# A change to a kernel

A Trainium2 kernel in Tile for eight cores. Each change is traced through the code before it is run; then its result is given, and at the end why.

## The inputs

From the reference program:

~~~python
D_MODEL = 2048
BATCH = 1
SEQ = 256
DEPTH = 2
MIX_WIDTH = D_MODEL
MLSTM_WIDTH = MIX_WIDTH // 2
MLSTM_HEADS = 4
MLSTM_DV = MLSTM_WIDTH // MLSTM_HEADS
MLSTM_DK = MLSTM_DV // 2
MLSTM_CHUNK = 64
POOL_WIDTH = MIX_WIDTH - MLSTM_WIDTH
POOL_WINDOWS = (2, 4, 8, 16)
POOL_GROUP = POOL_WIDTH // len(POOL_WINDOWS)
EVEN_SIZES = (MLSTM_HEADS * MLSTM_DK, MLSTM_HEADS * MLSTM_DK, MLSTM_WIDTH, MLSTM_WIDTH, MLSTM_HEADS, MLSTM_HEADS, POOL_WIDTH)
EVEN_IN = sum(EVEN_SIZES)
GLA_HEADS = 4
GLA_DK_TOTAL = D_MODEL // 2
GLA_DV_TOTAL = D_MODEL
GLA_DK = GLA_DK_TOTAL // GLA_HEADS
GLA_DV = GLA_DV_TOTAL // GLA_HEADS
GLA_GATE_RANK = 16
GLA_TAU = 16.0
GLA_CHUNK = 32
ODD_SIZES = (GLA_DK_TOTAL, GLA_DK_TOTAL, GLA_DV_TOTAL, GLA_DV_TOTAL, GLA_GATE_RANK)
ODD_IN = sum(ODD_SIZES)
PEER_KEYS = 128
PEER_EXPERTS = PEER_KEYS * PEER_KEYS
PEER_HEADS = 8
PEER_QDIM = 256
PEER_HALF = PEER_QDIM // 2
PEER_TOPK = 16
PEER_BLOCK = 128
N_EVEN = (DEPTH + 1) // 2
N_ODD = DEPTH // 2
def setup_float32(seed: int = 0) -> dict:
    key = jax.random.key(0)
    ks = jax.random.split(key, 21)
    f32 = jnp.float32
    def nrm(k, shape, std):
        return jax.random.normal(k, shape, f32) * std
    def gain(k, shape):
        return 1.0 + 0.02 * jax.random.normal(k, shape, f32)
    return {
        'x': jax.random.normal(ks[0], (BATCH, SEQ, D_MODEL), f32),
        'e_norm': gain(ks[1], (N_EVEN, D_MODEL)),
        'e_w_in': nrm(ks[2], (N_EVEN, D_MODEL, EVEN_IN), D_MODEL ** -0.5),
        'e_b_igate': nrm(ks[3], (N_EVEN, MLSTM_HEADS), 0.1),
        'e_b_fgate': 3.0 + nrm(ks[4], (N_EVEN, MLSTM_HEADS), 0.5),
        'e_head_gain': gain(ks[5], (N_EVEN, MLSTM_WIDTH)),
        'e_w_pool': nrm(ks[6], (N_EVEN, len(POOL_WINDOWS), POOL_GROUP, POOL_GROUP), POOL_GROUP ** -0.5),
        'e_pool_scale': gain(ks[7], (N_EVEN, POOL_WIDTH)),
        'e_w_out': nrm(ks[8], (N_EVEN, MIX_WIDTH, D_MODEL), MIX_WIDTH ** -0.5),
        'o_norm': gain(ks[9], (N_ODD, D_MODEL)),
        'o_w_in': nrm(ks[10], (N_ODD, D_MODEL, ODD_IN), D_MODEL ** -0.5),
        'o_w_gate': nrm(ks[11], (N_ODD, GLA_GATE_RANK, GLA_DK_TOTAL), GLA_GATE_RANK ** -0.5),
        'o_b_gate': nrm(ks[12], (N_ODD, GLA_DK_TOTAL), 0.1),
        'o_head_gain': gain(ks[13], (N_ODD, GLA_DV_TOTAL)),
        'o_w_out': nrm(ks[14], (N_ODD, GLA_DV_TOTAL, D_MODEL), GLA_DV_TOTAL ** -0.5),
        'f_norm': gain(ks[15], (DEPTH, D_MODEL)),
        'f_w_q': nrm(ks[16], (DEPTH, D_MODEL, PEER_HEADS * PEER_QDIM), D_MODEL ** -0.5),
        'f_sub_keys': nrm(ks[17], (DEPTH, PEER_HEADS, 2, PEER_KEYS, PEER_HALF), PEER_HALF ** -0.5),
        'f_u': nrm(ks[18], (DEPTH, PEER_EXPERTS, D_MODEL), D_MODEL ** -0.5),
        'f_v': nrm(ks[19], (DEPTH, PEER_EXPERTS, D_MODEL), PEER_HEADS ** -0.5),
        'final_norm': gain(ks[20], (D_MODEL,)),
    }
def setup_float32(seed=0):
    import zlib
    import numpy as np
    out = dict(_drawn_inputs(seed))
    spreads = {}
    factors = {'e_b_igate': 200.0, 'o_head_gain': 28.488, 'final_norm': 23.652}
    for name, (base, spread) in spreads.items():
        noise = np.random.default_rng([zlib.crc32(name.encode()), seed]).standard_normal(out[name].shape)
        drawn = base * np.exp(spread * noise) if base else spread * noise
        out[name] = jnp.asarray(drawn.astype(out[name].dtype))
    for name, factor in factors.items():
        out[name] = (out[name] * factor).astype(out[name].dtype)
    return out
def setup_inputs():
    return {k: jnp.asarray(v).astype(jnp.bfloat16) for k, v in setup_float32(0).items()}
~~~

## The kernel

This version passes the check below. Parts that the changes do not touch are left out, as marked.

~~~python
import numpy as np
import ml_dtypes
from contextlib import ExitStack
import concourse.bass as bass
import concourse.tile as tile
from concourse import mybir
from concourse.kernels.custom_comms.mesh import (
    tile_mesh_allgather_device,
    tile_mesh_alltoall_device,
)
F32 = mybir.dt.float32
BF = mybir.dt.bfloat16
HF = mybir.dt.float16
I32 = mybir.dt.int32
U8 = mybir.dt.uint8
ALU = mybir.AluOpType
AF = mybir.ActivationFunctionType
AX = mybir.AxisListType
RG = [list(range(8))]
EPS = 1e-6
CA, CB, HB = "core_a", "core_b", "hbm"
ALL = (CA, CB, HB)
HD = (CA, CB)
# ... lines 24 to 43 left out
def bc(ap, axis, n):
    a = ap.unsqueeze(axis)
    shape = list(a.shape)
    shape[axis] = n
    return a.broadcast_to(shape)
def kernel(tc, ins, outs):
    nc = tc.nc
    V, S, G, T = nc.vector, nc.scalar, nc.gpsimd, nc.tensor
    pid = nc.partition_id()
    hd = pid // 2
    hf = pid % 2
    es = ExitStack()
    def inl(name, arr, dt=np.float32):
        return nc.inline_tensor(np.ascontiguousarray(arr).astype(dt), name=name)
    with es:
        const = es.enter_context(tc.tile_pool(name="const", bufs=1))
        sm = es.enter_context(tc.tile_pool(name="sm", bufs=1))
        act = es.enter_context(tc.tile_pool(name="act", bufs=5))
        wb = es.enter_context(tc.tile_pool(name="wb", bufs=7))
        utp = es.enter_context(tc.tile_pool(name="utp", bufs=11))
        rawp = es.enter_context(tc.tile_pool(name="rawp", bufs=4))
        wk = es.enter_context(tc.tile_pool(name="wk", bufs=2))
        PS = bass.MemoryType.PSUM
        acc = es.enter_context(tc.tile_pool(name="acc", bufs=4, space=PS))
        tpp = es.enter_context(tc.tile_pool(name="tpp", bufs=2, space=PS))
        ms = es.enter_context(tc.tile_pool(name="ms", bufs=2, space=PS))
        def acc_t(dt=F32):
            return acc.tile([128, 512 if dt == F32 else 1024], dt, tag="acc", name="acc")
        def tp_t(dt=BF):
            return tpp.tile([128, 1024], dt, tag="tp", name="tp")
        def ms_t(dt=F32):
            return ms.tile([128, 512 if dt == F32 else 1024], dt, tag="ms", name="ms")
        t2p = es.enter_context(tc.tile_pool(name="t2p", bufs=6))
        xcp = es.enter_context(tc.tile_pool(name="xcp", bufs=2))
        class Carve:
            def __init__(self, name):
                self.t = act_t(name)
                self.o = 0
            def __call__(self, shape, dt):
                n = 1
                for d in shape[1:]:
# ... lines 85 to 96 left out
        def t2_t(name, shape):
            t = t2p.tile([128, 512], F32, tag="t2", name=name)
            n = 1
            for d in shape[1:]:
                n *= d
            a = t[: shape[0], :n]
            if len(shape) == 3:
                a = a.rearrange("p (a b) -> p a b", a=shape[1])
            if len(shape) == 4:
                a = a.rearrange("p (a b c) -> p a b c", a=shape[1], b=shape[2])
            return a
        def act_t(name):
            return act.tile([128, 4128], BF, tag="act", name=name)
        S.preload_act_table_set("natural_log_exp_and_others")
        def ln_set():
            tc.keep_in_program_order(S.preload_act_table_set("natural_log_exp_and_others"))
        def w8_t(name, cols):
            return wb.tile([128, 4096], BF, tag="wb", name=name)[:, : 16 * cols].rearrange("p (k c) -> p k c", k=16)
        bf16 = ml_dtypes.bfloat16
        eye = np.eye(128, dtype=np.float32)
        identb = const.tile([128, 128], BF, name="identb")
        identh = const.tile([128, 128], HF, name="identh")
        identf = const.tile([128, 128], F32, name="identf")
        onesf = const.tile([128, 128], F32, name="onesf")
        onesb = const.tile([128, 8], BF, name="onesb")
        eps_t = const.tile([128, 1], F32, name="eps_t")
        one_t = const.tile([128, 1], F32, name="one_t")
        iotab = const.tile([128, 16], BF, name="iotab")
        iotaw = const.tile([128, 128, 8], BF, name="iotaw")
        iota7 = const.tile([128, 128], I32, name="iota7")
        iota8 = const.tile([128, 256], I32, name="iota8")
        maskneg = const.tile([128, 256], F32, name="maskneg")
        mask64 = const.tile([128, 128], U8, name="mask64")
        bpool = const.tile([128, 2, 256], BF, name="bpool")
        sel = const.tile([128, 16], F32, name="sel")
# ... lines 132 to 136 left out
        e_g = const.tile([128, 16], BF, name="e_g")
# ... lines 138 to 151 left out
        wpool = const.tile([128, 2, 128], BF, name="wpool")
# ... lines 153 to 155 left out
        ones256 = const.tile([128, 256], F32, name="ones256")
# ... lines 157 to 164 left out
        bif = const.tile([128, 2], BF, name="bif")
# ... lines 166 to 181 left out
        colb = const.tile([128, 14], BF, name="colb")
        colf = const.tile([128, 14], F32, name="colf")
        ncol = [0]
        def col_load(ap1d, n):
            o = ncol[0]
            ncol[0] += n
            G.dma_start(colb[:, o : o + n], ap1d.rearrange("(n p) -> p n", p=128))
            return colf[:, o : o + n]
        gain_e = col_load(ins["e_head_gain"][0], 1)
        pscale = col_load(ins["e_pool_scale"][0], 1)
        g_f0 = col_load(ins["f_norm"][0], 2)
        g_f1 = col_load(ins["f_norm"][1], 2)
        g_o = col_load(ins["o_norm"][0], 2)
# ... lines 195 to 198 left out
        wgate_b = const.tile([16, 256], BF, name="wgate_b")
        wgate = const.tile([16, 256], F32, name="wgate")
        G.dma_start(wgate_b[:], ins["o_w_gate"][0])
        G.tensor_copy(wgate[:], wgate_b[:])
        G.dma_start(iotab[:], inl("c_iotab", np.tile(np.arange(16), (128, 1)), bf16)[:])
        G.dma_start(iotaw[:], inl("c_iotaw", np.tile(np.repeat(np.arange(128), 8).reshape(1, 128, 8), (128, 1, 1)), bf16)[:])
        G.dma_start(iota7[:], inl("c_iota7", np.tile(np.arange(128), (128, 1)), np.int32)[:])
        G.dma_start(iota8[:], inl("c_iota8", np.tile(ar, (128, 1)), np.int32)[:])
# ... lines 207 to 209 left out
        def rsqrt_cols(dst, src, n):
            lt = wk.tile([128, src.shape[1]], F32, tag="lnt%d" % src.shape[1], name="lnt")
            S.activation(lt[:], src, AF.Ln, bias=eps_t[:], scale=1.0 / n)
            S.activation(dst, lt[:], AF.Exp, scale=-0.5)
        def row_bcast(rs, dt, name):
            ps = ms_t()
            for j in range(2):
                dg = wk.tile([128, 128], F32, tag="dg", name="dg")
                V.tensor_scalar(dg[:], identf[:], rs[:, j : j + 1], None, ALU.mult)
                T.matmul(ps[:, j * 128 : j * 128 + 128], onesf[:], dg[:], start=True, stop=True)
            rb = sm.tile([128, 256], dt, tag="rb%d" % (dt == F32), name=name + "_rb")
            S.copy(rb[:], ps[:, :256])
            return rb
        class UT:
            def __init__(self, L):
                self.ud = ins["f_u"][L].rearrange("(b p) d -> p b d", p=128)
                self.n = 0
                self.raw = {}
                self.uts = []
            def load(self, b):
                if b < 16 and b not in self.raw:
                    self.raw[b] = rawp.tile([128, 2048], BF, tag="raw", name="raw")
                    nc.sync.dma_start(self.raw[b][:], self.ud[:, b, :])
            def fill(self, n, eng="VS"):
                for _ in range(n):
                    if self.n >= 32:
                        return
                    b, q = divmod(self.n, 2)
                    if q == 0:
                        self.load(b)
                        self.uts.append(utp.tile([128, 16, 128], BF, tag="ut", name="ut"))
                    raw, ut = self.raw[b], self.uts[b]
                    tp = tp_t()
                    for kk in range(8):
                        k = q * 8 + kk
                        ins_ = T.transpose(tp[:, kk * 128 : kk * 128 + 128], raw[:, k * 128 : k * 128 + 128], identb[:])
                        if kk == 0:
                            tc.keep_in_program_order(ins_)
                    dst = ut[:, q * 8 : q * 8 + 8, :].rearrange("p k e -> p (k e)")
                    if eng[self.n % len(eng)] == "S":
                        S.copy(dst, tp[:])
                    else:
                        V.tensor_copy(dst, tp[:])
                    self.n += 1
                    if q == 1:
                        self.load(b + 4)
        def peer_w(L):
            wq = w8_t("p%dwq" % L, 256)
            nc.sync.dma_start(wq, ins["f_w_q"][L].rearrange("(k p) f -> p k f", p=128))
            kb = sm.tile([128, 2, 128], BF, tag="kb", name="kb")
            nc.sync.dma_start(kb[:], ins["f_sub_keys"][L, 0].rearrange("s n c -> n s c"))
            return wq, kb
        def peer_k(pw):
            wq, kb = pw
            kT = sm.tile([128, 2, 128], F32, tag="kT", name="kT")
            tp = ms_t(BF)
            for p in range(2):
                i_ = T.transpose(tp[:, p * 128 : p * 128 + 128], kb[:, p, :], identb[:])
                if p == 0:
                    tc.keep_in_program_order(i_)
            V.tensor_copy(kT[:], tp[:, :256].rearrange("p (s n) -> p s n", s=2))
            return wq, kT
        ut0 = UT(0)
        ut1 = UT(1)
        hT = act_t("hT")[:, :4096].bitcast(HF).rearrange("p (k t) -> p k t", k=16)
        for k4 in range(4):
            tp = tp_t()
# ... lines 277 to 286 left out
        ssx = sm.tile([128, 2], F32, name="ssx")
        junkx = rawp.tile([128, 2048], BF, tag="raw", name="junkx")
        for j in range(2):
            S.activation(junkx[:], xsb[:, j, :], AF.Square, accum_out=ssx[:, j : j + 1])
        junk = sm.tile([128, 512], BF, name="junk")
        rsx = sm.tile([128, 2], F32, name="rsx")
        rsqrt_cols(rsx[:], ssx[:], 2048)
        nrsx = sm.tile([128, 2], F32, name="nrsx")
        V.tensor_scalar(nrsx[:], rsx[:], -1.0, None, ALU.mult)
        rbx = row_bcast(rsx, F32, "x")
        def out_w(wsrc, name):
            wo = w8_t(name, 256)
            nc.sync.dma_start(wo, wsrc)
            return wo
        wo_e = out_w(ins["e_w_out"][0].rearrange("(k p) f -> p k f", p=128), "eo_w")
        pw0 = peer_w(0)
        for b in range(4):
            ut0.load(b)
        ec = Carve("ec")
        sig = ec([128, 2, 128], F32)
        gif = sm.tile([128, 4], F32, name="gif")
        gj = sm.tile([128, 8], F32, name="gj")
        zBs = []
        for j in range(2):
# ... lines 311 to 314 left out
            V.scalar_tensor_tensor(gj[:], zB[:, 128:136], rsx[:, j : j + 1], sel[:, 8:16], ALU.mult, ALU.mult, accum_out=gif[:, 2 + j : 3 + j])
            V.tensor_scalar(sig[:, j, :], zB[:, 0:128], nrsx[:, j : j + 1], 44.0, ALU.mult, ALU.min)
        V.tensor_scalar(gif[:, 0:2], gif[:, 0:2], bif[:, 0:1], None, ALU.add)
        V.tensor_scalar(gif[:, 2:4], gif[:, 2:4], bif[:, 1:2], None, ALU.add)
        xres = xcp.tile([128, 2, 256], F32, tag="xc", name="xres")
        vaug = ec([128, 2, 257], HF)
        V.memset(vaug[:, :, 256:257], 1.0)
        pin = ec([128, 2, 256], HF)
        qkT = ec([128, 2, 256], HF)
        def even_qk():
            for m in range(2):
                ps = acc_t()
                for k in range(16):
                    T.matmul(ps[:, :256], wqk[:, k, m * 128 : m * 128 + 128], hT[:, k, :], start=k == 0, stop=k == 15)
                V.scalar_tensor_tensor(qkT[:, m, :], ps[:, :256], 1.0 if m == 0 else 128.0**-0.5, rbx[:], ALU.mult, ALU.mult)
        def even_v():
            for j in range(2):
                zA = acc_t()
                for k in range(16):
                    T.matmul(zA[:, :256], hT[:, k, j * 128 : j * 128 + 128], wzv[:, k, :], start=k == 0, stop=k == 15)
                S.activation(vaug[:, j, 0:256], zA[:, 0:256], AF.Copy, scale=rsx[:, j : j + 1])
        def even_p():
            for j in range(2):
                zA = acc_t()
                for k in range(16):
                    T.matmul(zA[:, :256], hT[:, k, j * 128 : j * 128 + 128], wzp[:, k, :], start=k == 0, stop=k == 15)
                V.tensor_scalar(pin[:, j, :], zA[:, 0:256], rsx[:, j : j + 1], None, ALU.mult)
# ... lines 342 to 351 left out
        S.activation(lg, ab, AF.Exp, scale=-1.0)
        S.activation(lg, lg, AF.Ln, bias=one_t[0:1, :])
        V.scalar_tensor_tensor(lf, fr, 0.0, lg, ALU.min, ALU.subtract)
        V.tensor_tensor_scan(br, ones256[0:1, :], lf, 0.0, ALU.mult, ALU.add)
        V.tensor_tensor(ar_, ir, br, ALU.subtract)
        V.tensor_tensor_scan(Mr, ones256[0:1, :], ar_, 0.0, ALU.mult, ALU.max)
        V.tensor_tensor(em, br, Mr, ALU.add)
        S.activation(em, em, AF.Exp, scale=-1.0)
        cps = ms_t()
        for j in range(2):
            T.matmul(cps[:, j : j + 1], ar_[:, j * 128 : j * 128 + 128], one_t[0:1, :], start=True, stop=True)
            T.matmul(cps[:, 2 + j : 3 + j], em[:, j * 128 : j * 128 + 128], one_t[0:1, :], start=True, stop=True)
        cols = sm.tile([128, 4], F32, name="cols")
        V.tensor_copy(cols[:], cps[:, 0:4])
        mps = ms_t()
        T.matmul(mps[:, 0:256], onesf[0:1, :], Mr, start=True, stop=True)
        negM = ec([128, 256], F32)
        S.activation(negM, mps[:, 0:256], AF.Copy, scale=-1.0)
        S.activation(sig, sig, AF.Exp)
        S.activation(sig, sig, AF.Ln, bias=one_t[:])
        S.activation(sig, sig, AF.Exp, scale=-1.0)
        even_v()
        ut0.fill(2)
        SD = []
        for s in range(2):
            n = 256 - 128 * s
            dm = ec([128, n], F32)
            V.scalar_tensor_tensor(dm, negM[:, 128 * s :], cols[:, s : s + 1], maskneg[:, :n], ALU.add, ALU.min)
            S.activation(dm, dm, AF.Exp)
            ps = acc_t()
            T.matmul(ps[:, :n], qkT[:, 1, s * 128 : s * 128 + 128], qkT[:, 0, s * 128 :], start=True, stop=True)
            sd = wk.tile([128, n], HF, tag="sd%d" % s, name="sd")
            V.tensor_tensor(sd[:], ps[:, :n], dm, ALU.mult)
            SD.append(sd)
        even_p()
        ut0.fill(2)
        ybuf = sm.tile([128, 516], BF, tag="pay", name="ybuf")[:, :512].bitcast(HF)
        hm = ec([128, 2, 128], HF)
        st = sm.tile([128, 2, 4], F32, name="st")
        for j in range(2):
            ps = acc_t()
            T.matmul(ps[:, :257], SD[0][:, j * 128 : j * 128 + 128], vaug[:, 0, :], start=True, stop=j == 0)
            if j:
                T.matmul(ps[:, :257], SD[1][:], vaug[:, 1, :], start=False, stop=True)
            V.tensor_scalar(st[:, j, 0:1], ps[:, 256:257], cols[:, 2 + j : 3 + j], None, ALU.max)
            V.tensor_scalar(st[:, j, 1:2], ps[:, 256:257], -1.0, None, ALU.mult)
            V.tensor_tensor(st[:, j, 0:1], st[:, j, 0:1], st[:, j, 1:2], ALU.max)
# ... lines 399 to 402 left out
            V.scalar_tensor_tensor(hm[:, j, :], ps[:, 0:128], st[:, j, 3:4], sig[:, j, :], ALU.mult, ALU.mult)
        tp = ms_t(HF)
        for j in range(2):
            T.transpose(tp[:, j * 128 : j * 128 + 128], hm[:, j, :], identh[:])
        V.tensor_scalar(ybuf[:, 0:256], tp[:, 0:256], gain_e[:, 0:1], None, ALU.mult)
        mixT = ec([128, 2, 256], HF)
        for ct in range(2):
            ps = acc_t()
            for j in range(2):
                T.matmul(ps[:, :256], pin[:, j, ct * 128 : ct * 128 + 128], bpool[:, j, :], start=j == 0, stop=j == 1)
            V.tensor_copy(mixT[:, ct, :], ps[:, :256])
        ps = acc_t()
# ... lines 415 to 419 left out
            for j in range(2):
                T.transpose(tp[:, i * 256 + j * 128 : i * 256 + j * 128 + 128], xs[:, j, i * 128 : i * 128 + 128], identb[:])
        S.copy(xres[:], tp[:, :512].rearrange("p (i t) -> p i t", i=2))
        ut0.fill(2)
        def gather(dst, src):
            tile_mesh_allgather_device(tc, dst, src, "R p f -> S p R f", replica_groups=RG)
        def out_proj(yall, wo, xold, name):
            xnew = xcp.tile([128, 2, 256], F32, tag="xc", name=name + "_x")
            for i in range(2):
                ps = acc_t()
                n = 0
                for (sl, off, kt) in yall:
                    T.matmul(ps[:, :256], wo[:, kt, i * 128 : i * 128 + 128], sl[:, off : off + 256], start=n == 0, stop=n == 15)
                    n += 1
                V.tensor_tensor(xnew[:, i, :], ps[:, :256], xold[:, i, :], ALU.add)
            return xnew
        def norm_gather(x, gcol, name, dt, fills):
            pay = sm.tile([128, 516], dt, tag="pay", name=name + "_pay")
            sq = sm.tile([128, 2, 256], BF, tag="sq", name=name + "_sq")
            for i in range(2):
                V.tensor_scalar(pay[:, i * 256 : i * 256 + 256], x[:, i, :], gcol[:, i : i + 1], None, ALU.mult)
                S.activation(sq[:, i, :], x[:, i, :], AF.Square)
            ps = ms_t()
            for j in range(2):
                for i in range(2):
                    T.matmul(ps[:, j : j + 1], sq[:, i, j * 128 : j * 128 + 128], onesb[:, 0:1], start=i == 0, stop=i == 1)
            V.tensor_copy(pay[:, 512:516].bitcast(F32), ps[:, 0:2])
            al = act_t(name + "_all").bitcast(dt).rearrange("p (c f) -> p c f", c=8)
            gather(al.bitcast(F32), pay[:].bitcast(F32))
            fills()
            ss = sm.tile([128, 2], F32, tag="ss", name=name + "_ss")
            V.tensor_reduce(ss[:], al[:, :, 512:516].bitcast(F32).rearrange("p c j -> p j c"), AX.X, ALU.add)
            rs = sm.tile([128, 2], F32, tag="rs", name=name + "_rs")
            rsqrt_cols(rs[:], ss[:], 2048)
            return al, rs
        def hk(al, k):
            return al[:, k // 2, (k % 2) * 256 : (k % 2) * 256 + 256]
        def peer(L, x, gcol, pw, ut, fills, mid, post):
            nm = "p%d" % L
            dt = HF if L == 0 else BF
            wq, kT = pw
            al, rs = norm_gather(x, gcol, nm, dt, fills)
            vd = ins["f_v"][L].rearrange("(b p) d -> p b d", p=128)
            vts = []
            def vload(s):
                vts.append(w8_t("vt", 256))
                d_ = nc.sync.dma_start(vts[s], vd[:, :, s * 256 : s * 256 + 256])
                if s == 0:
                    tc.keep_in_program_order(d_)
            for s in range(5):
                vload(s)
            nrs = sm.tile([128, 2], F32, tag="nrs", name=nm + "nrs")
            V.tensor_scalar(nrs[:], rs[:], -1.0, None, ALU.mult)
            qT = t2_t(nm + "qT", [128, 2, 256])
            for p in range(2):
                ps = acc_t()
                for k in range(16):
                    T.matmul(ps[:, :256], wq[:, k, p * 128 : p * 128 + 128], hk(al, k), start=k == 0, stop=k == 15)
                S.copy(qT[:, p, :], ps[:, :256])
            rb = row_bcast(rs, dt, nm)
            aln = act_t(nm + "aln")[:, :4096].bitcast(dt).rearrange("p (k t) -> p k t", k=16)
            for c in range(4):
                V.tensor_tensor(
                    aln[:, c * 4 : c * 4 + 4, :].rearrange("p (c i) t -> p c i t", i=2),
                    al[:, c * 2 : c * 2 + 2, 0:512].rearrange("p c (i t) -> p c i t", i=2),
                    bc(bc(rb[:], 1, 2), 1, 2),
                    ALU.mult,
                )
            sc = t2_t(nm + "sc", [128, 2, 2, 128])
            for j in range(2):
                ps = ms_t()
                for p in range(2):
                    T.matmul(ps[:, p * 128 : p * 128 + 128], qT[:, p, j * 128 : j * 128 + 128], kT[:, p, :], start=True, stop=True)
                V.scalar_tensor_tensor(
                    sc[:, j].bitcast(I32),
# ... lines 495 to 500 left out
            top = sm.tile([128, 2, 2, 16], F32, tag="top", name=nm + "top")
            tmp = sm.tile([128, 256], F32, tag="mr", name=nm + "mr")
# ... lines 503 to 508 left out
            cv = sm.tile([128, 2, 16], F32, tag="cv", name=nm + "cv")
# ... lines 510 to 519 left out
            ti = sm.tile([128, 2, 2, 16], I32, tag="ti", name=nm + "ti")
            tib = sm.tile([128, 2, 2, 16], BF, tag="tib", name=nm + "tib")
            V.tensor_scalar(ti[:].rearrange("p a b c -> p (a b c)"), top[:].bitcast(I32).rearrange("p a b c -> p (a b c)"), 127, None, ALU.bitwise_and)
            V.tensor_copy(tib[:], ti[:])
            ij = sm.tile([128, 2, 2, 16], I32, tag="ij", name=nm + "ij")
            ijb = sm.tile([128, 2, 2, 16], BF, tag="ijb", name=nm + "ijb")
# ... lines 526 to 529 left out
            pay = sm.tile([128, 2, 3, 16], BF, tag="lpay", name=nm + "lpay")
            eq = sm.tile([128, 2, 256], BF, tag="eq", name=nm + "eq")
# ... lines 532 to 542 left out
            wx = sm.tile([128, 2, 16], F32, tag="wx", name=nm + "wx")
            wst = sm.tile([128, 2, 4], F32, tag="wst", name=nm + "wst")
            for j in range(2):
                V.tensor_scalar(wst[:, j, 0:1], cv[:, j, 0:1], nrs[:, j : j + 1], None, ALU.mult)
                S.activation(wx[:, j, :], cv[:, j, :], AF.Exp, bias=wst[:, j, 0:1], scale=rs[:, j : j + 1], accum_out=wst[:, j, 1:2])
                V.reciprocal(wst[:, j, 2:3], wst[:, j, 1:2])
                V.tensor_scalar(pay[:, j, 2, :], wx[:, j, :], wst[:, j, 2:3], None, ALU.mult)
            ge = act_t(nm + "ge")[:, :4096].rearrange("p (b t) -> p b t", b=16)
            def u_gemm(lo, hi):
                for b2 in range(lo, hi):
                    ps = acc_t()
                    for b in range(2):
                        for k in range(16):
                            T.matmul(ps[:, b * 256 : b * 256 + 256], ut.uts[b2 * 2 + b][:, k, :], aln[:, k, :], start=k == 0, stop=k == 15)
                    g_ = S.activation(ge[:, b2 * 2 : b2 * 2 + 2, :].rearrange("p b t -> p (b t)"), ps[:], AF.Gelu)
                    if b2 == 0:
                        tc.keep_in_program_order(g_)
            u_gemm(0, 4)
            lall = sm.tile([128, 8, 96], BF, tag="lall", name=nm + "lall")
            gather(lall[:], pay[:].rearrange("p a b c -> p (a b c)"))
            lc = sm.tile([128, 2, 3, 128], BF, tag="lc", name=nm + "lc")
            V.tensor_copy(
# ... lines 565 to 571 left out
            L3 = sm.tile([128, 3, 32], BF, tag="L3", name=nm + "L3")
            V.tensor_copy(L3[:], lt[:, :768].rearrange("p (q t) -> p q t", q=3)[:, :, bass.ds(pid * 32, 32)])
            Gs = act_t(nm + "Gs")[:, :4096].rearrange("p (s e t) -> p s e t", s=8, t=32)
            for c in range(4):
                oh1 = t2_t(nm + "oh1", [128, 512]).bitcast(BF).rearrange("p (e t) -> p e t", t=8)
                oh2 = t2_t(nm + "oh2", [128, 512]).bitcast(BF).rearrange("p (e t) -> p e t", t=8)
                V.tensor_tensor(oh2, iotaw[:], bc(L3[:, 1, c * 8 : c * 8 + 8], 1, 128), ALU.is_equal)
                V.tensor_tensor(oh2, oh2, bc(L3[:, 2, c * 8 : c * 8 + 8], 1, 128), ALU.mult)
                V.tensor_tensor(oh1, iotaw[:], bc(L3[:, 0, c * 8 : c * 8 + 8], 1, 128), ALU.is_equal)
                for h in range(2):
                    ps = ms_t()
                    for tt in range(4):
                        T.matmul(ps[:, tt * 128 : tt * 128 + 128], oh2[:, :, h * 4 + tt], oh1[:, :, h * 4 + tt], start=True, stop=True)
                    dst = Gs[:, :, :, c * 8 + h * 4 : c * 8 + h * 4 + 4].rearrange("p s e t -> p t s e")
                    src = ps[:].rearrange("p (t s e) -> p t s e", t=4, s=8)
                    S.copy(dst, src)
            Gr = act_t(nm + "Gr")[:, :4096]
            tile_mesh_alltoall_device(
                tc,
# ... lines 591 to 594 left out
            Gv = Gr.rearrange("p (r e t) -> p e r t", r=8, t=32)
            ut.fill(32, "S")
            u_gemm(4, 8)
            ln_set()
            mid()
            for b4 in range(4):
                gv_ = ge[:, b4 * 4 : b4 * 4 + 4, :].rearrange("p b (r t) -> p b r t", r=8)
                V.tensor_tensor(gv_, gv_, Gv[:, b4 * 4 : b4 * 4 + 4], ALU.mult)
            y2 = act_t(nm + "y2")[:, :4096].rearrange("p (s f) -> p s f", s=8)
            for s in range(8):
                if s >= len(vts):
                    vload(s)
                vt = vts[s]
                ps = acc_t()
                for i in range(2):
                    for b in range(16):
                        T.matmul(ps[:, i * 256 : i * 256 + 256], vt[:, b, i * 128 : i * 128 + 128], ge[:, b, :], start=b == 0, stop=b == 15)
                S.copy(y2[:, s, :], ps[:])
            rv = act_t(nm + "rv")[:, :4096].rearrange("p (r f) -> p r f", r=8)
            tile_mesh_alltoall_device(tc, rv, y2, replica_groups=RG)
            post()
            xnew = xcp.tile([128, 2, 256], F32, tag="xc", name=nm + "x")
            for i in range(2):
# ... lines 618 to 620 left out
                V.tensor_tensor(xnew[:, i, :], ps[:, :256], x[:, i, :], ALU.add)
            return xnew
        yall = act_t("yall")[:, :4096].bitcast(HF).rearrange("p (c f) -> p c f", c=8)
        gather(yall, ybuf)
        pw0 = peer_k(pw0)
        ut0.fill(6)
        x1 = out_proj([(yall[:, c, :], i * 256, i * 8 + c) for i in range(2) for c in range(8)], wo_e, xres, "eo")
        def odd_load():
            ow = ins["o_w_in"][0].rearrange("(k p) f -> p k f", p=128)
            wgl = sm.tile([128, 16, 16], BF, name="wgl")
            nc.sync.dma_start(wgl[:], ow[:, :, 6144:6160])
            wq = w8_t("owq", 256)
            nc.sync.dma_start(wq, ow[:, :, bass.ds(hd * 256, 256)])
            wkk = w8_t("owk", 256)
            nc.sync.dma_start(wkk, ow[:, :, bass.ds(hd * 256 + 1024, 256)])
            wr = w8_t("owr", 256)
            nc.sync.dma_start(wr, ow[:, :, bass.ds(pid * 256 + 4096, 256)])
            wv = []
            wv.append(w8_t("owv0", 256))
            nc.sync.dma_start(wv[0], ow[:, :, bass.ds(pid * 256 + 2048, 256)])
            wv.append(w8_t("owv1", 256))
            nc.sync.dma_start(wv[1], ow[:, :, bass.ds(hd * 512 - hf * 256 + 2304, 256)])
            return wgl, wq, wkk, wr, wv
        def mid0():
            for b in range(4):
                ut1.load(b)
        x2 = peer(0, x1, g_f0, pw0, ut0, lambda: ut0.fill(6), mid0, lambda: ut1.fill(6))
        wgl, wq, wkk, wr, wv = odd_load()
        al, rs = norm_gather(x2, g_o, "od", HF, lambda: ut1.fill(4))
        rb = row_bcast(rs, F32, "od")
        ps = acc_t()
        for k in range(16):
            T.matmul(ps[0:16, :256], wgl[:, k, :], hk(al, k), start=k == 0, stop=k == 15)
        glT = t2_t("glT", [16, 256])
        V.tensor_tensor(glT, ps[0:16, :256], rb[0:16, :], ALU.mult)
        lsp = ms_t()
        for i in range(2):
            T.matmul(lsp[:, i * 256 : i * 256 + 256], wgate[:, i * 128 : i * 128 + 128], glT, start=True, stop=True)
        lg = t2_t("olg", [128, 2, 256])
        lab = t2_t("olab", [128, 2, 256])
# ... lines 661 to 664 left out
        S.activation(lab, lab, AF.Exp, scale=-1.0)
        S.activation(lab, lab, AF.Ln, bias=one_t[:])
        V.scalar_tensor_tensor(lg, lg, 0.0, lab, ALU.min, ALU.subtract)
        for i in range(2):
            V.tensor_tensor_scan(bb[:, i], ones256[:], lg[:, i], 0.0, ALU.mult, ALU.add)
        oc = Carve("oc")
        qk = oc([128, 2, 2, 256], F32)
        for m, w in ((0, wq), (1, wkk)):
            for i in range(2):
                ps = acc_t()
                for k in range(16):
                    T.matmul(ps[:, :256], w[:, k, i * 128 : i * 128 + 128], hk(al, k), start=k == 0, stop=k == 15)
                if m == 0:
                    V.scalar_tensor_tensor(qk[:, m, i, :], ps[:, :256], 1.0 / 16.0, rb[:], ALU.mult, ALU.mult)
                else:
                    V.tensor_tensor(qk[:, m, i, :], ps[:, :256], rb[:], ALU.mult)
        IT = 1.0 / 16.0
        ex = t2_t("oex", [128, 2, 256])
        xx = t2_t("oxx", [128, 2, 256])
        qA = sm.tile([128, 2, 128], BF, name="qA")
        kA = sm.tile([128, 2, 128], BF, name="kA")
        qB = sm.tile([128, 2, 2, 64], BF, name="qB")
        kB = sm.tile([128, 2, 2, 64], BF, name="kB")
        qD = sm.tile([128, 2, 256], BF, name="qD")
        kD = sm.tile([128, 2, 256], BF, name="kD")
# ... lines 690 to 694 left out
        V.tensor_tensor(qA[:], qk[:, 0, :, 128:256], ex[:, :, 128:256], ALU.mult)
        b4 = lambda t_: t_.rearrange("p i (n l) -> p i n l", n=2)
        xx2 = t2_t("oxx2", [128, 2, 256])
        ex2 = t2_t("oex2", [128, 2, 256])
# ... lines 699 to 715 left out
        S.activation(ex3, xx3, AF.Exp, scale=IT)
        V.tensor_tensor(qD[:], qk[:, 0], ex3, ALU.mult)
        ex4 = t2_t("oex4", [128, 2, 256])
        S.activation(ex4, xx3, AF.Exp, scale=-IT)
        V.tensor_tensor(kD[:], qk[:, 1], ex4, ALU.mult)
        attA = sm.tile([128, 128], BF, name="attA")
# ... lines 722 to 725 left out
        att = sm.tile([128, 2, 128], BF, name="att")
# ... lines 727 to 737 left out
        nrs = sm.tile([128, 2], F32, name="onrs")
        V.tensor_scalar(nrs[:], rs[:], -1.0, None, ALU.mult)
        for j in range(2):
            ps = acc_t()
            for k in range(16):
                T.matmul(ps[:, :256], hk(al, k)[:, j * 128 : j * 128 + 128], wr[:, k, :], start=k == 0, stop=k == 15)
            er = wk.tile([128, 256], F32, tag="er", name="er")
            V.tensor_scalar(er[:], ps[:, :256], nrs[:, j : j + 1], 44.0, ALU.mult, ALU.min)
            S.activation(er[:], er[:], AF.Exp)
            S.activation(er[:], er[:], AF.Ln, bias=one_t[:])
            S.activation(er[:], er[:], AF.Exp, scale=-1.0)
            V.scalar_tensor_tensor(sil[:, j, :], ps[:, :256], rs[:, j : j + 1], er[:], ALU.mult, ALU.mult)
        vv = oc([128, 2, 512], BF)
        for j in range(2):
            ps = acc_t()
            for h in range(2):
                for k in range(16):
                    T.matmul(ps[:, h * 256 : h * 256 + 256], hk(al, k)[:, j * 128 : j * 128 + 128], wv[h][:, k, :], start=k == 0, stop=k == 15)
            S.activation(vv[:, j, :], ps[:], AF.Copy, scale=rs[:, j : j + 1])
        wo_o = out_w(ins["o_w_out"][0].rearrange("(k p) f -> p k f", p=128), "oo_w")
        pw1 = peer_w(1)
        ut1.fill(2, "V")
        ob = sm.tile([128, 2, 256], BF, name="oob")
        st2 = sm.tile([128, 2, 2], F32, name="st2")
        for j in range(2):
            ps = acc_t()
            if j == 0:
                T.matmul(ps[:], att[:, 0, :], vv[:, 0, :], start=True, stop=True)
            else:
                T.matmul(ps[:], attA[:], vv[:, 0, :], start=True, stop=False)
                T.matmul(ps[:], att[:, 1, :], vv[:, 1, :], start=False, stop=True)
            S.activation(junk[:, :512], ps[:], AF.Square, accum_out=st2[:, j, 0:1])
            rsqrt_cols(st2[:, j, 1:2], st2[:, j, 0:1], 512)
            V.scalar_tensor_tensor(ob[:, j, :], ps[:, :256], st2[:, j, 1:2], sil[:, j, :], ALU.mult, ALU.mult)
        yo = sm.tile([128, 516], BF, tag="pay", name="yo")[:, :512]
# ... lines 773 to 778 left out
        yall2 = act_t("yall2")[:, :4096].rearrange("p (c f) -> p c f", c=8)
        gather(yall2, yo)
        pw1 = peer_k(pw1)
        ut1.fill(6)
        x3 = out_proj([(yall2[:, c, :], i * 256, c * 2 + i) for c in range(8) for i in range(2)], wo_o, x2, "oo")
        x4 = peer(1, x3, g_f1, pw1, ut1, lambda: ut1.fill(6), lambda: None, lambda: None)
        fb = sm.tile([128, 2, 256], BF, name="fb")
        sq = sm.tile([128, 2, 256], BF, tag="sq", name="fsq")
        for i in range(2):
            V.tensor_scalar(fb[:, i, :], x4[:, i, :], g_fin[:, i : i + 1], None, ALU.mult)
            S.activation(sq[:, i, :], x4[:, i, :], AF.Square)
        pay = sm.tile([128, 516], BF, tag="pay", name="fpay")
        ps = ms_t()
# ... lines 792 to 802 left out
        ss = sm.tile([128, 2], F32, tag="ss", name="fss")
        V.tensor_reduce(ss[:], fal[:, :, 512:516].bitcast(F32).rearrange("p c j -> p j c"), AX.X, ALU.add)
        rs = sm.tile([128, 2], F32, tag="rs", name="frs")
        rsqrt_cols(rs[:], ss[:], 2048)
        fo = act_t("fo")[:, :4096].rearrange("p (j c d) -> p j c d", j=2, c=8)
        od = outs[0][0].rearrange("(j p) (c d) -> p j c d", p=128, c=8)
# ... lines 809 to 817 left out
~~~

## The check

Each version is built for the chip and then run in the instruction-level simulator with its race detector on. The run must end, and the outputs must be finite and agree with the reference within bounds. A version can fail by a data race, a semaphore race, a deadlock, NaN or inf, wrong values, a read of memory that it has not written, or a refusal by the build. The simulator fills memory that was never written with NaN and refuses most reads of bytes that still belong to an earlier tile. Tile gives a tile its slot at its first write; tiles of one tag take their slots in the order in which the code first writes them, while other ready work may be reordered; a deadlock over slots is found when the kernel is built.

## Change 1, to the kernel above

~~~diff
--- before.py
+++ after.py
@@ -220,23 +220,31 @@
             rb = sm.tile([128, 256], dt, tag="rb%d" % (dt == F32), name=name + "_rb")
             S.copy(rb[:], ps[:, :256])
             return rb
+        def qdma(dst, src, pin=True):
+            if pin:
+                tc.keep_in_program_order(S.dma_start(dst, src))
+            else:
+                nc.sync.dma_start(dst, src)
         class UT:
             def __init__(self, L):
                 self.ud = ins["f_u"][L].rearrange("(b p) d -> p b d", p=128)
                 self.n = 0
                 self.raw = {}
                 self.uts = []
-            def load(self, b):
-                if b < 16 and b not in self.raw:
-                    self.raw[b] = rawp.tile([128, 2048], BF, tag="raw", name="raw")
-                    nc.sync.dma_start(self.raw[b][:], self.ud[:, b, :])
+            def loads(self, n, pin=True):
+                for _ in range(n):
+                    b = len(self.raw)
+                    if b < 16:
+                        self.raw[b] = rawp.tile([128, 2048], BF, tag="raw", name="raw")
+                        qdma(self.raw[b][:], self.ud[:, b, :], pin)
             def fill(self, n, eng="VS"):
                 for _ in range(n):
                     if self.n >= 32:
                         return
                     b, q = divmod(self.n, 2)
                     if q == 0:
-                        self.load(b)
+                        if b not in self.raw:
+                            self.loads(min(4, 16 - b))
                         self.uts.append(utp.tile([128, 16, 128], BF, tag="ut", name="ut"))
                     raw, ut = self.raw[b], self.uts[b]
                     tp = tp_t()
@@ -251,8 +259,6 @@
                     else:
                         V.tensor_copy(dst, tp[:])
                     self.n += 1
-                    if q == 1:
-                        self.load(b + 4)
         def peer_w(L):
             wq = w8_t("p%dwq" % L, 256)
             nc.sync.dma_start(wq, ins["f_w_q"][L].rearrange("(k p) f -> p k f", p=128))
@@ -300,8 +306,7 @@
             return wo
         wo_e = out_w(ins["e_w_out"][0].rearrange("(k p) f -> p k f", p=128), "eo_w")
         pw0 = peer_w(0)
-        for b in range(4):
-            ut0.load(b)
+        ut0.loads(4, pin=False)
         ec = Carve("ec")
         sig = ec([128, 2, 128], F32)
         gif = sm.tile([128, 4], F32, name="gif")
@@ -371,7 +376,6 @@
         S.activation(sig, sig, AF.Ln, bias=one_t[:])
         S.activation(sig, sig, AF.Exp, scale=-1.0)
         even_v()
-        ut0.fill(2)
         SD = []
         for s in range(2):
             n = 256 - 128 * s
@@ -384,7 +388,7 @@
             V.tensor_tensor(sd[:], ps[:, :n], dm, ALU.mult)
             SD.append(sd)
         even_p()
-        ut0.fill(2)
+        ut0.fill(1, "V")
         ybuf = sm.tile([128, 516], BF, tag="pay", name="ybuf")[:, :512].bitcast(HF)
         hm = ec([128, 2, 128], HF)
         st = sm.tile([128, 2, 4], F32, name="st")
@@ -420,7 +424,7 @@
             for j in range(2):
                 T.transpose(tp[:, i * 256 + j * 128 : i * 256 + j * 128 + 128], xs[:, j, i * 128 : i * 128 + 128], identb[:])
         S.copy(xres[:], tp[:, :512].rearrange("p (i t) -> p i t", i=2))
-        ut0.fill(2)
+        ut0.fill(2, "VS")
         def gather(dst, src):
             tile_mesh_allgather_device(tc, dst, src, "R p f -> S p R f", replica_groups=RG)
         def out_proj(yall, wo, xold, name):
@@ -454,7 +458,7 @@
             return al, rs
         def hk(al, k):
             return al[:, k // 2, (k % 2) * 256 : (k % 2) * 256 + 256]
-        def peer(L, x, gcol, pw, ut, fills, mid, post):
+        def peer(L, x, gcol, pw, ut, fills, mid, steps, post):
             nm = "p%d" % L
             dt = HF if L == 0 else BF
             wq, kT = pw
@@ -463,11 +467,7 @@
             vts = []
             def vload(s):
                 vts.append(w8_t("vt", 256))
-                d_ = nc.sync.dma_start(vts[s], vd[:, :, s * 256 : s * 256 + 256])
-                if s == 0:
-                    tc.keep_in_program_order(d_)
-            for s in range(5):
-                vload(s)
+                qdma(vts[s], vd[:, :, s * 256 : s * 256 + 256])
             nrs = sm.tile([128, 2], F32, tag="nrs", name=nm + "nrs")
             V.tensor_scalar(nrs[:], rs[:], -1.0, None, ALU.mult)
             qT = t2_t(nm + "qT", [128, 2, 256])
@@ -476,7 +476,10 @@
                 for k in range(16):
                     T.matmul(ps[:, :256], wq[:, k, p * 128 : p * 128 + 128], hk(al, k), start=k == 0, stop=k == 15)
                 S.copy(qT[:, p, :], ps[:, :256])
-            rb = row_bcast(rs, dt, nm)
+                if p == 0:
+                    rb = row_bcast(rs, dt, nm)
+            for s in range(5):
+                vload(s)
             aln = act_t(nm + "aln")[:, :4096].bitcast(dt).rearrange("p (k t) -> p k t", k=16)
             for c in range(4):
                 V.tensor_tensor(
@@ -555,9 +558,9 @@
                         for k in range(16):
                             T.matmul(ps[:, b * 256 : b * 256 + 256], ut.uts[b2 * 2 + b][:, k, :], aln[:, k, :], start=k == 0, stop=k == 15)
                     g_ = S.activation(ge[:, b2 * 2 : b2 * 2 + 2, :].rearrange("p b t -> p (b t)"), ps[:], AF.Gelu)
-                    if b2 == 0:
-                        tc.keep_in_program_order(g_)
+                    tc.keep_in_program_order(g_)
             u_gemm(0, 4)
+            ut.fill(32 - ut.n - 4 if ut.n < 28 else 0, "S")
             lall = sm.tile([128, 8, 96], BF, tag="lall", name=nm + "lall")
             gather(lall[:], pay[:].rearrange("p a b c -> p (a b c)"))
             lc = sm.tile([128, 2, 3, 128], BF, tag="lc", name=nm + "lc")
@@ -597,19 +600,22 @@
             u_gemm(4, 8)
             ln_set()
             mid()
+            vload(5)
+            vload(6)
             for b4 in range(4):
                 gv_ = ge[:, b4 * 4 : b4 * 4 + 4, :].rearrange("p b (r t) -> p b r t", r=8)
                 V.tensor_tensor(gv_, gv_, Gv[:, b4 * 4 : b4 * 4 + 4], ALU.mult)
             y2 = act_t(nm + "y2")[:, :4096].rearrange("p (s f) -> p s f", s=8)
             for s in range(8):
-                if s >= len(vts):
-                    vload(s)
                 vt = vts[s]
                 ps = acc_t()
                 for i in range(2):
                     for b in range(16):
                         T.matmul(ps[:, i * 256 : i * 256 + 256], vt[:, b, i * 128 : i * 128 + 128], ge[:, b, :], start=b == 0, stop=b == 15)
                 S.copy(y2[:, s, :], ps[:])
+                if s == 0:
+                    vload(7)
+                steps(s)
             rv = act_t(nm + "rv")[:, :4096].rearrange("p (r f) -> p r f", r=8)
             tile_mesh_alltoall_device(tc, rv, y2, replica_groups=RG)
             post()
@@ -623,30 +629,42 @@
         yall = act_t("yall")[:, :4096].bitcast(HF).rearrange("p (c f) -> p c f", c=8)
         gather(yall, ybuf)
         pw0 = peer_k(pw0)
-        ut0.fill(6)
+        ut0.fill(5)
+        ut0.loads(4)
         x1 = out_proj([(yall[:, c, :], i * 256, i * 8 + c) for i in range(2) for c in range(8)], wo_e, xres, "eo")
-        def odd_load():
+        owd = {}
+        def odd_load(s):
             ow = ins["o_w_in"][0].rearrange("(k p) f -> p k f", p=128)
-            wgl = sm.tile([128, 16, 16], BF, name="wgl")
-            nc.sync.dma_start(wgl[:], ow[:, :, 6144:6160])
-            wq = w8_t("owq", 256)
-            nc.sync.dma_start(wq, ow[:, :, bass.ds(hd * 256, 256)])
-            wkk = w8_t("owk", 256)
-            nc.sync.dma_start(wkk, ow[:, :, bass.ds(hd * 256 + 1024, 256)])
-            wr = w8_t("owr", 256)
-            nc.sync.dma_start(wr, ow[:, :, bass.ds(pid * 256 + 4096, 256)])
-            wv = []
-            wv.append(w8_t("owv0", 256))
-            nc.sync.dma_start(wv[0], ow[:, :, bass.ds(pid * 256 + 2048, 256)])
-            wv.append(w8_t("owv1", 256))
-            nc.sync.dma_start(wv[1], ow[:, :, bass.ds(hd * 512 - hf * 256 + 2304, 256)])
-            return wgl, wq, wkk, wr, wv
+            cols = {
+                1: ("q", hd * 256),
+                2: ("k", hd * 256 + 1024),
+                3: ("r", pid * 256 + 4096),
+                4: ("v0", pid * 256 + 2048),
+                5: ("v1", hd * 512 - hf * 256 + 2304),
+            }
+            if s in cols:
+                nm_, off = cols[s]
+                owd[nm_] = w8_t("ow" + nm_, 256)
+                qdma(owd[nm_], ow[:, :, bass.ds(off, 256)])
+            if s == 6:
+                owd["o"] = w8_t("oo_w", 256)
+                qdma(owd["o"], ins["o_w_out"][0].rearrange("(k p) f -> p k f", p=128))
+                wgl = sm.tile([128, 16, 16], BF, name="wgl")
+                qdma(wgl[:], ow[:, :, 6144:6160])
+                owd["gl"] = wgl
         def mid0():
-            for b in range(4):
-                ut1.load(b)
-        x2 = peer(0, x1, g_f0, pw0, ut0, lambda: ut0.fill(6), mid0, lambda: ut1.fill(6))
-        wgl, wq, wkk, wr, wv = odd_load()
-        al, rs = norm_gather(x2, g_o, "od", HF, lambda: ut1.fill(4))
+            ut1.loads(4)
+        def steps0(s):
+            odd_load(s)
+        def fills0():
+            ut0.loads(4)
+            ut0.fill(7, "VSVSVSV")
+        x2 = peer(0, x1, g_f0, pw0, ut0, fills0, mid0, steps0, lambda: ut1.fill(5, "VSVSV"))
+        wgl, wq, wkk, wr, wv, wo_o = owd["gl"], owd["q"], owd["k"], owd["r"], (owd["v0"], owd["v1"]), owd["o"]
+        def fills_o():
+            ut1.fill(3, "VSV")
+            ut1.loads(4)
+        al, rs = norm_gather(x2, g_o, "od", HF, fills_o)
         rb = row_bcast(rs, F32, "od")
         ps = acc_t()
         for k in range(16):
@@ -678,6 +696,7 @@
                     V.scalar_tensor_tensor(qk[:, m, i, :], ps[:, :256], 1.0 / 16.0, rb[:], ALU.mult, ALU.mult)
                 else:
                     V.tensor_tensor(qk[:, m, i, :], ps[:, :256], rb[:], ALU.mult)
+        pw1 = peer_w(1)
         IT = 1.0 / 16.0
         ex = t2_t("oex", [128, 2, 256])
         xx = t2_t("oxx", [128, 2, 256])
@@ -754,9 +773,7 @@
                 for k in range(16):
                     T.matmul(ps[:, h * 256 : h * 256 + 256], hk(al, k)[:, j * 128 : j * 128 + 128], wv[h][:, k, :], start=k == 0, stop=k == 15)
             S.activation(vv[:, j, :], ps[:], AF.Copy, scale=rs[:, j : j + 1])
-        wo_o = out_w(ins["o_w_out"][0].rearrange("(k p) f -> p k f", p=128), "oo_w")
-        pw1 = peer_w(1)
-        ut1.fill(2, "V")
+        ut1.fill(4, "VS")
         ob = sm.tile([128, 2, 256], BF, name="oob")
         st2 = sm.tile([128, 2, 2], F32, name="st2")
         for j in range(2):
@@ -779,9 +796,13 @@
         yall2 = act_t("yall2")[:, :4096].rearrange("p (c f) -> p c f", c=8)
         gather(yall2, yo)
         pw1 = peer_k(pw1)
-        ut1.fill(6)
+        ut1.fill(4)
+        ut1.loads(4)
         x3 = out_proj([(yall2[:, c, :], i * 256, c * 2 + i) for c in range(8) for i in range(2)], wo_o, x2, "oo")
-        x4 = peer(1, x3, g_f1, pw1, ut1, lambda: ut1.fill(6), lambda: None, lambda: None)
+        def fills1():
+            ut1.loads(4)
+            ut1.fill(7, "VSVSVSV")
+        x4 = peer(1, x3, g_f1, pw1, ut1, fills1, lambda: None, lambda s: None, lambda: None)
         fb = sm.tile([128, 2, 256], BF, name="fb")
         sq = sm.tile([128, 2, 256], BF, tag="sq", name="fsq")
         for i in range(2):
~~~

### Trace

1. Hunks in order.
- `qdma` adds a DMA issued on the ACT queue, pinned by `tc.keep_in_program_order`, or a sync one with `pin=False`.
- `UT.load(b)` becomes `loads(n)`, taking the next `n` blocks; tag "raw", pool `rawp`, `bufs=4`. `fill` no longer loads `b + 4` after `q == 1`.
- `ut0.loads(4, pin=False)` replaces four sync loads.
- Early `ut0.fill` calls become none, 1, 2 and later 5, then `ut0.loads(4)`.
- `peer` gains `steps`; the five `vload`s move behind the `qT` loop, `row_bcast` goes inside it, every Gelu is pinned, and an extra `ut.fill` stands after `u_gemm(0, 4)`.
- `vload(5)`, `vload(6)` after `mid()`, `vload(7)` at `s == 0`; tag "wb", 7 slots.
- `odd_load(s)` spreads the odd weights over `steps0`; `pw1` moves earlier.
- `fills0`, `fills_o`, `fills1` hold new load and fill sequences; tags "raw", "ut", "tp".

2. Is a DMA on the ACT queue legal? The Trainium skill's DMA page says that plain transfers belong on SP or ACT as HWDGE. No transfer in `qdma` casts: `f_u`, `f_v`, `o_w_in`, `o_w_out` are bfloat16 and the tiles are `BF`. Legal.

3. Do the "wb" tiles find slots in layer 0? At `peer(0)` the live ones are `wo_e` and `wq`. `vload(0..4)` takes five more; all come after the `qT` matmuls. `vload(5)` and `vload(6)` need the slots of `wo_e` and `wq`, whose last readers are `out_proj` and the `qT` loop, both earlier. `vload(7)` needs the slot of `vts[0]`, read by the matmuls of `s == 0`, just before it. `odd_load(1)` needs `vts[1]`, read in trip 1; `odd_load(6)` needs `vts[6]`, read in trip 6. `peer_w(1)` needs `vts[7]`, read in trip 7. Every release precedes the pinned write that wants it.

4. Who writes the odd weights before their first read? `cols` gives "q", "k", "r", "v0", "v1" at `s` 1 to 5 and "o", "gl" at 6, with the same column offsets as before. `wgl, wq, wkk, wr, wv, wo_o = ...` unpacks them after `peer` returns. The names agree, and the tuple `wv[h]` indexes like the list.

5. The first raw blocks. `junkx` and raw 0 to 3 make five tiles on four slots; `junkx` is free once its Squares end, before anything needs it back. `fill(1)` does n=0, `fill(2, "VS")` n=1 and 2, `fill(5)` n=3 to 7. So blocks 0 to 3 are fully transposed, with n=8. `ut0.loads(4)` then takes blocks 4 to 7 into the slots of raw 0 to 3, all of whose readers come earlier. Sound.

6. `fills0` next: `ut0.loads(4)` then `ut0.fill(7, "VSVSVSV")`. Here `len(self.raw)` is 8, so the loads are blocks 8 to 11. Are the slots of blocks 4 to 7 free? Nothing between the previous `ut0.loads(4)` and `fills0` calls `fill`: `out_proj` and `norm_gather` do not. n is still 8, so blocks 4 to 7 are unread and all four slots are occupied. Four pinned ACT DMAs stand in front of the transposes that would release what they wait for.

7. Can the later transposes run anyway, being on TensorE? n=8 and n=9 read raw 4, and `tpp` has two slots, so both can be transposed with no ACT work. That frees raw 4, and the DMA of block 8 can go. Block 9 needs raw 5, read at n=10 and 11. The tile `tp` of n=10 can take the slot of n=9, whose copy is chosen by `eng[self.n % len(eng)]`: 9 % 7 = 2, letter "V"; that of n=11 then needs the slot of n=8 or n=10: 8 % 7 = 1 and 10 % 7 = 3, both letter "S". So an `S.copy(dst, tp[:])`, of n=8 or n=10, must precede the transposes of n=11, and both copies are written behind the pinned DMAs on the same engine.

8. May that copy pass the pinned DMAs? The body of `keep_in_program_order` is not printed. Its existing use tells something: on ACT only the first Gelu and the table preload of `ln_set` were pinned, which suggests that other ACT instructions may not cross a pinned one. With that meaning, ACT must issue the DMA of block 9 before the copy of n=8. The cycle is: DMA 9 waits for raw 5, raw 5 for transposes n=11, these for the tp slot of n=8 or n=10, that for the ACT copy, and the copy for DMA 9 in order.

9. Is there a second tie, without the tp slot? `fill(7)` runs n=8 to 14; n=15, the second half of block 7, is done only by `ut.fill(32 - ut.n - 4 ...)` after `u_gemm(0, 4)`. Block 11 needs raw 7 released, so it needs n=15. The transpose of n=15 is pinned on TensorE behind the `u_gemm` matmuls. Those need `aln`, which needs `rb`, written by `S.copy(rb[:], ps[:, :256])` on ACT behind the pinned DMA of block 11. Again a ring, independent of which engine copies. It holds as long as pinning orders an engine's other instructions about the pinned one.

10. Layer 1: `fills_o` does fill n=5 to 7 and then loads blocks 4 to 7, which is sound. `fill(4, "VS")` and `fill(4)` take n=8 to 15; `ut1.loads(4)` takes blocks 8 to 11. `fills1` then loads 12 to 15 with n=16, raw 8 to 11 unread, and fills only n=16 to 22. The same shape as step 6.

11. The rest. `utp` has 11 slots; after `u_gemm(0, 4)` ten are free, and the extra fill of 13 takes n=15 to 27, up to block 13, so six more blocks fit. At n=24, `b not in self.raw` triggers `loads(4)` for 12 to 15 after blocks 8 to 11 are consumed. `row_bcast` inside the loop reads only `rs` and the constants `identf` and `onesf`. No fault there.

12. Weighing: no data hazard or wrong index appears, because slots and dependencies order the accesses. The fault met first is the slot cycle at `fills0`: four raw loads, pinned on ACT, ahead of the readers of the four occupied slots. It would be found when the kernel is built. The remaining doubt is the unseen meaning of the pin; if it ordered only pinned instructions among themselves, the unpinned copies could pass. The forecast is a deadlock.

Verdict before the run: it deadlocks (chance of passing: 10 in 100).

### Result

The version read memory that it had not written, or went out of bounds.

~~~text
concourse.bass_interp.WorkerFailure: Worker process crashed during simulation: 1 (exit code 1), 2 (exit code 1), 3 (exit code 1), 4 (exit code 1), 5 (exit code 1), 6 (exit code 1), 7 (exit code 1), 8 (exit code 1)
Worker 1 raised RuntimeError: Attempt to read data for sbuf tensor ut_760 (id: 85) accessed memory that's uninitialized
(The other workers' errors are in this exception's `raised`, and on stderr.)
~~~

## Trying a fix

The message reports a read of never-written bytes of SBUF tensor ut_760, a tile of tag "ut"; its failing instruction is not shown. `u_gemm(0, 4)` reads all 16 k-slices of `ut.uts[0]` to `ut.uts[7]`, so 16 half-block fills must precede it. Layer 0 now makes 1 + 2 + 5 = 8 before `peer`, and `fills0` adds 7, n=8 to 14. Block 7 has only k 0 to 7; n=15, which writes k 8 to 15, stands in the fill after `u_gemm(0, 4)`. Steps 9 and 11 place n=15 there but miss this read. The line at fault is `ut0.fill(7, "VSVSVSV")`; the old total was 18. One more fill is needed there, since blocks 4 to 7 are already loaded. Layer 1 reaches 5 + 3 + 4 + 4 + 7 = 23, enough.

~~~diff
--- before.py
+++ after.py
@@ -659,5 +659,5 @@
         def fills0():
             ut0.loads(4)
-            ut0.fill(7, "VSVSVSV")
+            ut0.fill(8, "VSVSVSV")
         x2 = peer(0, x1, g_f0, pw0, ut0, fills0, mid0, steps0, lambda: ut1.fill(5, "VSVSV"))
         wgl, wq, wkk, wr, wv, wo_o = owd["gl"], owd["q"], owd["k"], owd["r"], (owd["v0"], owd["v1"]), owd["o"]
~~~

With n=15 in `fills0`, block 7 is complete before `u_gemm(0, 4)`; the later fill shrinks from 13 to 12 and still ends at n=28. Eight of 11 "ut" slots are used before the first matmul group. The copy of n=15 goes to ACT, as 15 % 7 = 1. The feared slot cycle did not stop the build, and the reader of raw 7 now comes earlier, which eases it. A fault hidden further on, in layer 1 or the weight loads, is the remaining risk. Chance of passing: 84 in 100.

The patched version passed the check.

The run confirms that n=15 was the missing write: with `ut0.fill(8, "VSVSVSV")` in `fills0` the check passes; the patched version was not run on a chip. The patch cures the fault and takes back no load or pin of the change. It gives up only the place of one half-block, which moves from behind `u_gemm(0, 4)` to ahead of it. A fill of one unit just before `u_gemm(0, 4)` would also supply it, untested.

## Why change 1 failed

The deciding rule is how dependencies are tracked in Tile: a tile's reader waits only for writes placed before it in the code. A write placed later is ordered after the read, so it cannot supply the bytes. Before the change, layer 0 had two units of slack here: 18 fills against the 16 that the read needs. A chip would be harmed, since the product would use leftover SBUF bytes (not run).

The trace in hindsight. Step 9 held the fact but asked only whether block 11 could load, not who writes the bytes that `u_gemm(0, 4)` reads. Step 11 counts the extra fill correctly, yet its "No fault there" is false, and so is "no data hazard" in step 12.

Steps 6 to 9 count the occupied raw slots correctly, but the deadlock rests on step 8's inference about `keep_in_program_order`, whose body is not printed. The failing version was built and reached simulation, so no slot deadlock was found, and the slot cycle that step 12 names as the first fault is false. The patched version keeps the pinned `ut0.loads(4)` with blocks 4 to 7 unread, and its seven-letter pattern still gives the copy of n=8 to "S", so the ring of step 8 is refuted in both versions. Step 9's ring is refuted by the failing version's build; the repair moves n=15 ahead of `u_gemm(0, 4)`, so the patched version no longer has that ring in layer 0.

To carry over. When a change redistributes calls that each write part of a tile, sum the calls placed before each reader and compare the total with the parts that reader covers; a write placed later cannot supply it.
